# A change to a kernel

A Trainium2 kernel in raw Bass. Each change is traced through the code before it is run; then its result is given, and at the end why.

## The inputs

From the reference program:

~~~python
D_MODEL = 1024
BATCH = 1
SEQ = 1024
DEPTH = 1
DEC_BATCH = 8
DEC_SEQ = 4
PAST_LEN = 1024
PAGE_SIZE = 128
POOL_WIDTH = D_MODEL // 2
POOL_WINDOWS = (2, 4, 8, 16)
POOL_GROUP = POOL_WIDTH // len(POOL_WINDOWS)
POOL_HIST = max(POOL_WINDOWS) - 1
ATTN_WIDTH = D_MODEL - POOL_WIDTH
HEAD_DIM = 64
N_HEADS = ATTN_WIDTH // HEAD_DIM
IDX_HEADS = 4
IDX_DIM = 64
TOPK_MAX = 256
Q_BLOCK = 128
D_FF = 4 * D_MODEL
NORM_EPS = 1e-6
NEG_INF = -1e30
IN_SPLITS = (POOL_WIDTH, ATTN_WIDTH, ATTN_WIDTH, ATTN_WIDTH,
             IDX_HEADS * IDX_DIM, IDX_DIM, IDX_HEADS)
IN_WIDTH = sum(IN_SPLITS)
kernel_name = 'hymba_pool_dsa_hybrid_step'
_drawn_inputs = setup_inputs
def setup_inputs(seed: int = 0) -> dict:
    key = jax.random.key(seed)
    ks = jax.random.split(key, 20)
    n_pages = PAST_LEN // PAGE_SIZE
    n_used = DEC_BATCH * n_pages
    n_pool = (n_used * 5) // 4
    f32 = jnp.float32
    nrm = lambda k, s, sc=1.0: jax.random.normal(k, s, f32) * sc
    page_table = jax.random.permutation(ks[7], n_pool)[:n_used].reshape(DEC_BATCH, n_pages).astype(jnp.int32)
    return {
        'x_prompt': nrm(ks[0], (BATCH, SEQ, D_MODEL)),
        'x_sample': nrm(ks[1], (DEC_BATCH, DEC_SEQ, D_MODEL)),
        'cache_k': nrm(ks[2], (DEPTH, n_pool, PAGE_SIZE, N_HEADS, HEAD_DIM)),
        'cache_v': nrm(ks[3], (DEPTH, n_pool, PAGE_SIZE, N_HEADS, HEAD_DIM)),
        'cache_kidx': nrm(ks[4], (DEPTH, n_pool, PAGE_SIZE, IDX_DIM)),
        'state_pool': nrm(ks[5], (DEPTH, DEC_BATCH, POOL_HIST, POOL_WIDTH)),
        'page_table': page_table,
        'ln1': 1.0 + nrm(ks[8], (DEPTH, D_MODEL), 0.1),
        'w_in': nrm(ks[9], (DEPTH, D_MODEL, IN_WIDTH), D_MODEL ** -0.5),
        'w_pool': nrm(ks[10], (DEPTH, len(POOL_WINDOWS), POOL_GROUP, POOL_GROUP), POOL_GROUP ** -0.5),
        'pool_scale': 1.0 + nrm(ks[11], (DEPTH, POOL_WIDTH), 0.1),
        'w_out': nrm(ks[12], (DEPTH, D_MODEL, D_MODEL), D_MODEL ** -0.5),
        'ln2': 1.0 + nrm(ks[13], (DEPTH, D_MODEL), 0.1),
        'w_ff1': nrm(ks[14], (DEPTH, D_MODEL, D_FF), D_MODEL ** -0.5),
        'w_ff2': nrm(ks[15], (DEPTH, D_FF, D_MODEL), D_FF ** -0.5),
        'ln_f': 1.0 + nrm(ks[16], (D_MODEL,), 0.1),
    }
def setup_inputs(seed=0):
    import zlib
    import numpy as np
    out = dict(_drawn_inputs(seed))
    spreads = {}
    factors = {}
    for name, (base, spread) in spreads.items():
        noise = np.random.default_rng([zlib.crc32(name.encode()), seed]).standard_normal(out[name].shape)
        drawn = base * np.exp(spread * noise) if base else spread * noise
        out[name] = __import__('jax').numpy.asarray(drawn.astype(out[name].dtype))
    for name, factor in factors.items():
        out[name] = (out[name] * factor).astype(out[name].dtype)
    return out
~~~

## The kernel

This version passes the check below. Parts that the changes do not touch are left out, as marked.

~~~python
import concourse.bass as bass
from concourse import mybir
from contextlib import ExitStack
def hymba_pool_dsa_step(nc, x_prompt, x_sample, cache_k, cache_v, cache_kidx, state_pool, page_table,
                        ln1, w_in, w_pool, pool_scale, w_out, ln2, w_ff1, w_ff2, ln_f,
                        y_prompt, y_sample, k_prompt, v_prompt, kidx_prompt, pool_prompt,
                        k_sample, v_sample, kidx_sample, pool_sample):
    F = mybir.dt.float32
    R = mybir.dt.float32r
    I = mybir.dt.int32
    BF = mybir.dt.bfloat16
    U8 = mybir.dt.uint8
    ALU = mybir.AluOpType
    ACT = mybir.ActivationFunctionType
    P = 128
# ... lines 16 to 19 left out
    KC = D // P
# ... lines 21 to 29 left out
    DFF = w_ff1.shape[2]
# ... lines 31 to 35 left out
    TG = [(0, 384), (384, 384), (768, T - 768)]
# ... lines 37 to 56 left out
    N_OUT = 3 + 4 * C4
    N_FF = N_OUT + KC
    FG = 4
    NG = DFF // (FG * P)
    HT, ST, HK = T // 2, T // 4, KC // 2
    NPR = (DFF // P - FG) // 2
# ... lines 63 to 85 left out
    with ctx:
# ... lines 87 to 92 left out
        A_V = A_K + C4 * T * 4
        A_M = A_V + NT * AW * 4
        A_T = A_M + (moff[QB] + T) * 4
        A_W = A_T + KC * T * 4
# ... lines 97 to 170 left out
        HS = FG * T * 4
        hid_hi = [at(f"hid_hi{i}", A_V + 2 * i * HS, [P, FG, T], R) for i in range(2)]
        hid_lo = [at(f"hid_lo{i}", A_V + (2 * i + 1) * HS, [P, FG, T], R) for i in range(2)]
# ... lines 174 to 185 left out
        WB = KC * P * 4
        w_raw = [at(f"w_raw{s}", A_W + s * WB, [P, KC * P], F) for s in range(2)]
        w_hi = [at(f"w_hi{s}", A_W + (2 + s) * WB, [P, KC * P], R) for s in range(2)]
        w_lo = [at(f"w_lo{s}", A_W + (4 + s) * WB, [P, KC * P], R) for s in range(2)]
        u_sb = [at(f"u_sb{i}", A_W + (5 - i) * WB, [P, HT], F) for i in range(2)]
        wr = w_raw + [at(f"wr{2 + s}", A_W + (2 + s) * WB, [P, KC * P], F) for s in range(2)]
        wl_hi = [at(f"wl_hi{i}", A_X + 2 * i * WB, [P, KC * P], R) for i in range(FG)]
        wl_lo = [at(f"wl_lo{i}", A_X + (2 * i + 1) * WB, [P, KC * P], R) for i in range(FG)]
        ygT = at("ygT", A_X + XN, [P, KC, T], F)
# ... lines 195 to 200 stand in the diff
            size = n
            for s in shape[1:]:
                size *= s
            t = at(name, small[0], shape, dt)
            small[0] += (size + 15) // 16 * 16
            return t
        ident = sm("ident", [P, P])
        g1 = sm("g1", [P, KC])
        g2 = sm("g2", [P, KC])
        lnfc = sm("lnfc", [P, KC])
        pscale = sm("pscale", [P, C4])
# ... lines 212 to 214 left out
        wpool = sm("wpool", [P, C4, P])
        pages = sm("pages", [1, NB * NPG], I)
        ssq = sm("ssq", [P, NT])
        nrm = sm("nrm", [P, 5, NT])
# ... lines 219 to 224 stand in the diff
        rep = sm("rep", [NS, G, P])
        rdenb = at("rdenb", small[0], [P, 2, 4, DH], F)
        assert C4 * NB * (HIST + TS) >= 2 * 4 * DH
        rstd = at("rstd", small[0] - G * P * 4 + P * 4, [P, T], F)
        ext = sm("ext", [P, C4, NB, HIST + TS])
        rcnt = sm("rcnt", [P, C4, 16])
        cnt = sm("cnt", [P, NR])
        lim = sm("lim", [P, NR])
        lack = sm("lack", [P, NR])
        sgn = sm("sgn", [P, NR])
        c_a = sm("c_a", [P, NR])
        c_b = sm("c_b", [P, NR])
        cand = sm("cand", [P, NR], I)
        delta = sm("delta", [P, NR], I)
        thr = sm("thr", [P, NR])
        need = sm("need", [P, NR])
# ... lines 241 to 249 left out
        bank = [ctx.enter_context(nc.psum_tensor(f"bank{b}", [P, 512], F)) for b in range(8)]
        plan, uses = {}, [0] * 8
# ... lines 252 to 352 left out
        for gi in range(NG - 1):
# ... lines 354 to 368 left out
        def sem(name):
            return ctx.enter_context(nc.semaphore(name))
        full = [sem(f"bank{b}_full") for b in range(8)]
        free = [sem(f"bank{b}_free") for b in range(8)]
# ... lines 373 to 378 left out
        s_rs = sem("rstd_steps")
        s_xsc = sem("rows_scaled")
        s_hi = sem("norm_high")
        s_w = [sem(f"weights_loaded{s}") for s in range(2)]
        s_whi, s_wlo = sem("weights_high"), sem("weights_low")
        s_wpart = sem("weights_low_parts")
        s_kwz = sem("kiwi_padding")
        s_qhi, s_qlo, s_qst = sem("queries_high"), sem("queries_low"), sem("queries_doubled")
        s_kid, s_klo, s_kid_dma = sem("kidx_high"), sem("kidx_low"), sem("kidx_stacked")
        s_krow = [sem(f"krow_stored{s}") for s in range(2)]
# ... lines 389 to 413 left out
        s_pst = sem("pool_stored")
        s_phi = sem("pool_high")
# ... lines 416 to 421 stand in the diff
        s_ohi, s_olo = sem("attention_high"), sem("attention_low")
        s_pg = [sem(f"page_loaded{s}") for s in range(PS)]
# ... lines 424 to 436 left out
        s_fs, s_hh, s_fl = sem("mlp_square"), sem("hidden_high"), sem("hidden_low")
        s_t12, s_tf, s_th, s_tl = sem("half_gained"), sem("half_sums"), sem("half_sums_high"), sem("half_sums_low")
        s_raw = [sem(f"pair_weights{i}") for i in range(4)]
        s_ws_, s_shi, s_slo = sem("weight_sums"), sem("sum_high"), sem("sum_low")
# ... lines 441 to 447 left out
        def wait_full(eng, name):
            b, u = plan[name]
            eng.wait_ge(full[b], u + 1)
            return bank[b]
        def wait_evac(eng, name):
            b, u = plan[name]
            eng.wait_ge(free[b], u + 1)
        def begin(pe, name):
            b, u = plan[name]
            if u:
                pe.wait_ge(free[b], u)
            return bank[b]
        def fullof(name):
            return full[plan[name][0]]
        def freeof(name):
            return free[plan[name][0]]
        def w_load(sp, n):
# ... lines 465 to 467 left out
            if n < N_OUT:
                c0 = in_cols[n]
                w = min(P, w_in.shape[2] - c0)
                sp.dma_start(dst[:, :, 0:w], win[:, :, c0:c0 + w]).then_inc(s_w[n % 2], 16)
            else:
                c0 = P * (n - N_OUT)
                sp.dma_start(dst, wout[:, :, c0:c0 + P]).then_inc(s_w[n % 2], 16)
# ... lines 475 to 481 left out
        def _(sp):
# ... lines 483 to 527 left out
            def x_load(n):
                i = xslot[n]
                if C4 <= n < KC - 1:
                    wait_full(sp, ("proj", N_OUT + n - C4 + 1, 2))
# ... lines 532 to 534 left out
            def up_load(s, i, n0, back):
# ... lines 536 to 538 left out
                sp.dma_start(dst, wf1[s, i]).then_inc(s_w[n % 2], 16)
# ... lines 540 to 559 left out
            def down_load(s, i, n0, back):
# ... lines 561 to 563 left out
                sp.dma_start(dst, wf2[s, i]).then_inc(s_w[n % 2], 16)
            for i in range(2, FG):
                up_load(0, i, N_FF, 0)
            for pr in range(NPR):
                if pr == 0:
                    sp.wait_ge(s_wlo, N_FF + FG)
                elif pr == 1:
                    wait_full(sp, ("up", 2, 0))
                    wait_full(sp, ("up", 3, 0))
                else:
                    sp.wait_ge(s_slo, 7 * (pr - 1))
# ... lines 575 to 578 left out
            def hidden_load(gi):
# ... lines 580 to 582 left out
                if gi == 0:
                    for s in range(2):
                        wait_full(sp, ("P7", NPR - 1, s))
                    dst = hraw[0]
                else:
                    if gi < 3:
                        for s in range(2):
                            wait_full(sp, ("P3", NPR - 1, s))
# ... lines 591 to 611 left out
        def _(pool):
# ... lines 613 to 632 left out
            nc.gpsimd.memset(zero[:, :], 0.0).then_inc(s_ident, 1)
            zero_w = zero[:, 0:1].broadcast_to([P, KC * P])
            WQ = 4
# ... lines 636 to 661 left out
            nc.gpsimd.memset(w_raw[0][:, :].rearrange("p (k n) -> p k n", k=KC)[:, :, DI + IH:P], 0.0).then_inc(s_kwz, 1)
# ... lines 663 to 673 left out
            for g in range(3):
                wait_evac(pool, ("proj", 0, g))
                wait_evac(pool, ("proj", 1, g))
# ... lines 677 to 718 left out
            def pool_part(c, i):
                src, es = chunk[c][:, :], ext[:, c]
                cur, ecur = (src, es) if i == 0 else (pwork[(i - 1) % 2][:, :], ew[:, (i - 1) % 2])
                if i == 0:
# ... lines 723 to 727 left out
                    for g in range(3):
                        wait_evac(pool, ("proj", N_U + c, g))
# ... lines 730 to 766 left out
            def mask_sum(j):
                v, r, n = rows_of(j)
                pool.wait_ge(s_mrk, j - ranked[0])
                nc.gpsimd.tensor_tensor(cum[0:r, 0:n], cum[0:r, 0:n], flag[0:r, 0:n], ALU.add).then_inc(s_msum, 1)
                pool.wait_ge(s_msum, j - ranked[0])
                dst = v if j < QB else smask_r[0:r, 0:n]
                nc.gpsimd.tensor_scalar(dst, cum[0:r, 0:n], -NEG, NEG, ALU.mult, ALU.add).then_inc(s_mask, 1)
# ... lines 774 to 794 left out
            nc.gpsimd.memset(ones[:, :], 1.0).then_inc(s_one, 1)
            for n in range(N_OUT + KM + 2, N_FF):
                proj_split(n)
# ... lines 798 to 804 stand in the diff
                nc.gpsimd.tensor_tensor(w_lo[n[0] % 2][:, :], w_raw[n[0] % 2][:, :],
                                        w_hi[n[0] % 2][:, :].bitcast(F), ALU.subtract).then_inc(s_wlo, 1)
            def block_no(n):
                return n, 16 * (n // 2 + 1), (WQ - 1) * N_FF + n + 1
            def after_tile(name):
                b, u = plan[name]
                return full[b], u + 1
            for i in range(FG):
                if i == 1:
                    pool.wait_ge(s_nl, 2 * KC)
                ff_split(block_no(N_FF + i), after_tile(("proj", N_FF + i - 2, 2)) if i < 2 else after_tile(("up", i - 2, 2)))
            def a_part(pr, c, h):
                return wr[2 * (pr % 2) + c][:, P * HK * h:P * HK * (h + 1)].rearrange("p (k n) -> p k n", k=HK)
            def sum_low(pr, i, src):
# ... lines 819 to 821 left out
                nc.gpsimd.tensor_tensor(hn_lo[:, 0:HK, c], src, hn_hi[:, 0:HK, c].bitcast(F), ALU.subtract).then_inc(s_slo, 1)
            for pr in range(NPR):
# ... lines 824 to 829 left out
                pool.wait_ge(s_slo, 7 * pr + 2)
                nc.gpsimd.tensor_tensor(a21, a22, a21, ALU.subtract).then_inc(s_ws_, 1)
                pool.wait_ge(s_ws_, 4 * pr + 2)
                nc.gpsimd.tensor_tensor(a11, a21, a11, ALU.add).then_inc(s_ws_, 1)
                sum_low(pr, 2, a21)
                pool.wait_ge(s_ws_, 4 * pr + 3)
                pool.wait_ge(s_slo, 7 * pr + 3)
# ... lines 837 to 841 left out
            pool.wait_ge(s_slo, 7 * NPR)
            for gi in range(NG - 1):
                for i in range(FG):
                    low = None
                    if gi == 0 and i < 2:
                        last, low = (s_slo, 7 * NPR), (s_cmb, 10 * NPR - (4 if i == 0 else 0))
                    elif i < 2:
                        last = after_tile(("dn", gi - 1, 2 * (i + 2) + 1, 2))
                    else:
                        last = after_tile(("dn", gi, 2 * (i - 2) + 1, 2))
                    ff_split(block_no(N_FF + FG + FG * gi + i), last, low)
            n0 = N_FF + FG + FG * (NG - 1)
            wait_full(pool, ("dn", NG - 2, 3, 2))
            for i in range(FG):
                n = n0 + i
                pool.wait_ge(s_w[n % 2], 16 * (n // 2 + 1))
                nc.gpsimd.tensor_tensor(wl_hi[i][:, :], w_raw[n % 2][:, :], zero_w, ALU.add).then_inc(s_whi, 1)
                pool.wait_ge(s_whi, (WQ - 1) * N_FF + n + 1)
                nc.gpsimd.tensor_tensor(wl_lo[i][:, :], w_raw[n % 2][:, :], wl_hi[i][:, :].bitcast(F),
                                        ALU.subtract).then_inc(s_wlo, 1)
            wait_full(pool, ("dn", NG - 2, KC - 1, 2))
            nc.gpsimd.memset(ysq[:, T:NT * P], 0.0).then_inc(s_ypad, 1)
        @block.scalar
        def _(act):
# ... lines 866 to 868 left out
            nc.scalar.activation(ws[:, 0:1], zero[:, 0:1], ACT.Sqrt).then_inc(s_tab, 1)
# ... lines 870 to 891 left out
            def evac(name, dst, src):
                wait_full(act, name)
                nc.scalar.activation(dst, src, ACT.Copy).then_inc(freeof(name), 1)
# ... lines 895 to 921 left out
            for g in range(3):
                wait_evac(act, ("proj", 0, g))
                wait_evac(act, ("proj", 1, g))
            wait_full(act, "hist")
            qh = qst[:, 0].rearrange("p (c u) n -> p c u n", u=2)
            for u in range(2):
                r = slice(DI * u, DI * u + DI)
                nc.scalar.activation(qh[r, :, u, :], qiT[r, 0:2, RT:NP], ACT.Copy).then_inc(s_qhi, 1)
# ... lines 930 to 933 left out
            for g in range(3):
                wait_evac(act, ("proj", 2, g))
            nc.scalar.activation(kst[0:DI, :], qiT[0:DI, 2, 0:NP], ACT.Copy).then_inc(s_kid, 1)
# ... lines 937 to 985 left out
            def proj_count(n, dst, rows_dst=None):
                for g, (t0, w) in enumerate(TG):
                    b = plan[("proj", n, g)][0]
                    if N_U <= n < N_V:
                        c = n - N_U
                        wait_full(act, ("proj", n, g))
                        nc.scalar.activation(pooled[:, c, t0:t0 + w], bank[b][:, 0:w], ACT.Copy, scale=float(2 << c)).then_inc(s_uw, 1)
# ... lines 993 to 1031 left out
            for c in range(C4):
# ... lines 1033 to 1037 left out
                    k_rows_free(C4 - 1)
                    proj_count(N_Q, qT[:, 0, :], krow[:, (C4 - 1) % 2])
                    k_rows_store(C4 - 1)
# ... lines 1041 to 1046 stand in the diff
                    nc.scalar.activation(cc_hi[:, c, t0:t0 + w], ps[:, 0:w], ACT.Identity,
                                         scale=pscale[:, c:c + 1]).then_inc(s_phi, 1)
            def pT_out(i):
                for hf in range(n_half(heads[i][0])):
                    if on_act(i, hf):
# ... lines 1052 to 1056 left out
                        evac(name, probT[:, i % 2, 512 * hf:512 * hf + w], bank[plan[name][0]][:, 0:w])
            def exps(u):
                for i in (2 * u, 2 * u + 1):
                    j, h = heads[i]
                    act.wait_ge(s_nm, i + 1)
                    nc.scalar.activation(prob[:, i % 4, 0:P * (j + 1)], prob[:, i % 4, 0:P * (j + 1)], ACT.Exp,
                                         bias=nmx[:, i % 4:i % 4 + 1], scale=DH ** -0.5,
                                         accum_out=den[:, j % 2, h:h + 1]).then_inc(s_exp, 1)
            def o_share(q):
# ... lines 1066 to 1069 left out
                nc.scalar.activation(onorm[:, q % 2, :, :], v[:, :, 1, :], ACT.Copy).then_inc(s_osh, 1)
            def o_high(q):
                j, half = q // 2, q % 2
                wait_evac(act, ("o", q))
                nc.scalar.activation(cc_hi[:, C4 + 2 * half:C4 + 2 * half + 2, P * j:P * j + P], onorm[:, q % 2, :, :],
                                     ACT.Copy).then_inc(s_ohi, 1)
# ... lines 1076 to 1118 left out
            def soT_out(g):
                name = ("soT", g)
                ps = wait_full(act, name)
                for c in range(C4):
                    for u in range(2):
                        src = ps[:, :].rearrange("p (c j h q) -> p c j h q", c=C4, j=BG, h=H)
                        dst = sampT[DH * u:DH * u + DH, c, BG * TS * g:BG * TS * (g + 1)]
                        nc.scalar.activation(dst.rearrange("p (j q) -> p j q", j=BG),
                                             src[DH * u:DH * u + DH, c, :, 2 * c + u, :], ACT.Copy).then_inc(
                                                 freeof(name) if 2 * c + u == 2 * C4 - 1 else s_sT, 1)
            nc.scalar.activation(ws[:, 0:1], ssq[:, 0:1], ACT.Sqrt)
            def h_square(x):
                m, (t0, w) = x[0], TG[x[1]]
                w = min(w, NP - t0)
                wait_evac(act, ("proj", N_OUT + m, x[1]))
# ... lines 1134 to 1178 left out
            def square(q):
                i, g = first_tiles[q]
                wait_evac(act, ("up", i, g))
                store(i, *TG[g])
            def half_gain(k):
                nc.scalar.activation(t_f["T4"][:, k, :], acc[:, k, HT:T], ACT.Identity, scale=g2[:, k:k + 1]).then_inc(s_t12, 1)
            def half_high(k):
                for i, n in enumerate(("T3", "T1", "T2", "T4")):
                    act.wait_ge(s_tf, 4 * k + i + 1)
                    nc.scalar.activation(t_hi[n][:, k, :], t_f[n][:, k, :], ACT.Copy).then_inc(s_th, 1)
            def sum_high(blk):
# ... lines 1190 to 1192 left out
                else:
                    wait_full(act, ("up", 3, 2))
                c = slice(HT + P * (blk % 4), HT + P * (blk % 4) + P)
                part, half, sums = ((0, 0, 0), (1, 0, 1), (1, 0, 2), (0, 0, 3), (0, 1, 0), (1, 1, 0), (1, 0, 4))[i]
                act.wait_ge(s_raw[2 * (pr % 2) + part], 16 * (pr // 2 + 1))
                if sums:
# ... lines 1199 to 1204 stand in the diff
                    for s in range(2):
                        wait_full(act, ("P6", NPR - 1, s))
                elif gi == 1:
                    act.wait_ge(s_fl, FG)
                else:
                    wait_full(act, ("dn", gi - 2, KC - 1, 2))
                for k in ks:
                    act.wait_ge(s_hd[2 * slot + k // 2], 16 * (gi // 2 + 1))
                    nc.scalar.activation(hid_hi[slot][:, k, :], src[:, k, :], ACT.Copy).then_inc(s_hh, 1)
# ... lines 1214 to 1216 left out
            half_high(0)
            for q in range(3):
# ... lines 1219 to 1227 stand in the diff
            for blk in range(4):
                sum_high(blk)
            for q in range(9, 12):
                square(q)
            for n in range(7 * NPR):
                pr, name = n // 7, PRODS[n % 7]
                if n + 4 < 7 * NPR:
                    sum_high(n + 4)
                if name == "P1":
                    if pr:
                        act.wait_ge(s_cmb, 10 * pr - 4)
                    for s in range(2):
# ... lines 1240 to 1245 stand in the diff
                    store(FG + 2 * pr + QUADS[name][1], HT * QUADS[name][2], HT)
            for gi in range(1, NG):
# ... lines 1248 to 1255 left out
            for q, (g, i, m) in enumerate(last_tiles):
                e, (t0, w) = 2 * i + m, TG[g]
# ... lines 1258 to 1278 left out
        def _(dve):
# ... lines 1280 to 1291 left out
            def stats(i):
                c = slice(*TT[i])
                dve.wait_ge(s_sq, TT[i][1])
                nc.vector.tensor_scalar(nrm[:, 0, c], ssq[:, c], 1.0 / D, EPS, ALU.mult, ALU.add).then_inc(s_ms, 1)
# ... lines 1296 to 1310 left out
            def mean(name, g):
                ps = wait_full(dve, name)
                n = 2 if name == ("hs", 2) else 3
                if n == 2:
                    nc.vector.tensor_scalar(nrm[0:NS, 0, NT - 1:NT], ps[0:NS, 2:3], 1.0 / D, EPS, ALU.mult,
                                            ALU.add).then_inc(s_hmean, 1)
                    dve.wait_ge(s_hmean, 1)
                nc.vector.tensor_scalar(nrm[:, 0, TT[g][0]:TT[g][0] + n], ps[:, 0:n], 1.0 / D, EPS, ALU.mult,
                                        ALU.add).then_inc(freeof(name), 1)
                nms[0] += 1
# ... lines 1321 to 1366 left out
            def scores_sum(entries):
                for j, h, hf, c, w in entries:
# ... lines 1369 to 1373 left out
                    else:
# ... lines 1375 to 1377 left out
                        nc.vector.scalar_tensor_tensor(dst, bank[plan[name][0]][:, 0:w], wq[:, j, h:h + 1], dst,
                                                       ALU.mult, ALU.add).then_inc(freeof(name), 1)
# ... lines 1380 to 1415 left out
            def search_round(it):
# ... lines 1417 to 1420 left out
                for i in range(ND):
# ... lines 1422 to 1424 left out
                    nc.vector.tensor_scalar(junk[0:r, i % 2, 0:n], v, cand[0:r, i:i + 1].bitcast(F), 0.0,
                                            ALU.is_lt, ALU.add, accum_out=cnt[0:r, i:i + 1]).then_inc(s_bs, 1)
# ... lines 1427 to 1466 left out
            def mask(j, part):
# ... lines 1468 to 1487 left out
                if part == 4:
                    nc.vector.tensor_scalar(v, cum[0:r, 0:n], -NEG, NEG, ALU.mult, ALU.add).then_inc(s_mask, 1)
# ... lines 1490 to 1501 left out
            def masked(name, dst, mask, w, m):
                ps = wait_full(dve, name)
                nc.vector.tensor_tensor_reduce(out=dst, in0=ps[:, 0:w], in1=mask, scale=1.0, scalar=-3.0e38,
                                               op0=ALU.add, op1=ALU.max, accum_out=m).then_inc(freeof(name), 1)
# ... lines 1506 to 1536 left out
            def shares(q):
                j, half = q // 2, q % 2
                dve.wait_ge(s_exp, 4 * q + 4)
                nc.vector.reciprocal(rden[:, j % 2, 4 * half:4 * half + 4], den[:, j % 2, 4 * half:4 * half + 4]).then_inc(s_rd, 1)
                rds[0] += 1
# ... lines 1542 to 1546 left out
                nc.vector.tensor_tensor(onorm[:, q % 2, :, :], v[:, :, 0, :], onorm[:, q % 2, :, :], ALU.mult).then_inc(freeof(name), 1)
            logits(0)
            logits(1)
# ... lines 1550 to 1560 stand in the diff
                        mask(j + ranked[0] + 1, c)
            o_norm(NU // 2 - 1)
            def s_logits(g):
                for i in range(3):
                    w = 512 if i < 2 else NS
                    masked(("sqk", g, i), sprob[:, g, 512 * i:512 * i + w], zero[:, 0:1].broadcast_to([P, w]), w,
# ... lines 1567 to 1597 left out
            def h_add(x):
# ... lines 1599 to 1601 left out
                dve.wait_ge(s_sqd, sq_order.index(x) + 1)
# ... lines 1603 to 1605 left out
                nc.vector.tensor_tensor(v, v, sqt[a % 2][:, 0:w], ALU.add).then_inc(s_sqa, 1)
# ... lines 1607 to 1610 left out
            def h_low(g):
                t0, w = TG[g]
# ... lines 1613 to 1615 left out
                                                   hn_hi[:, k, t0:t0 + w].bitcast(F), ALU.mult, ALU.subtract).then_inc(s_nl, 1)
            def root_columns(g):
                if g:
# ... lines 1619 to 1624 stand in the diff
                if v_upto[t] == G * NPG and v_upto[t - 1] < G * NPG:
                    s_norm(1)
                if m == KC - 1 and g == 1:
                    mean(("hs", 0), 0)
                    newton(slice(*TT[0]))
                if m == KC - 1 and g < 2:
# ... lines 1631 to 1637 stand in the diff
                nc.vector.tensor_copy(smp_sb[:, 512 * i:512 * i + 512], ps[:, :]).then_inc(freeof(("smp", i)), 1)
            ps = wait_full(dve, "smpT")
            wait_evac(dve, ("proj", N_FF - 1, 2))
            nc.vector.tensor_tensor(acc[:, :, NP:T], ps[:, 0:KC * NS].rearrange("p (k t) -> p k t", t=NS), acc[:, :, NP:T],
                                    ALU.add).then_inc(freeof("smpT"), 1)
            dve.wait_ge(s_sqs, 1)
            nc.vector.tensor_reduce(sqacc[:, NP:T], sqs[:, :, :].rearrange("p k t -> p t k"), mybir.AxisListType.X,
                                    ALU.add).then_inc(s_sqa, 1)
            root_columns(1)
            h_low(2)
            mean(("hs", 2), 2)
# ... lines 1649 to 1657 left out
            def first_out(q):
                i, g = first_tiles[q]
                name, (t0, w) = ("up", i, g), TG[g]
                wait_evac(dve, ("R", g))
                ps = wait_full(dve, name)
                read_out(ps, t0, w, 0, True).then_inc(freeof(name), 1)
                outs[0] += 1
            def half_sums(k):
# ... lines 1666 to 1670 left out
                nc.vector.scalar_tensor_tensor(t_f["T2"][:, k, :], acc[:, k, 0:HT], a, t_f["T3"][:, k, :], ALU.mult, ALU.add).then_inc(s_tf, 1)
# ... lines 1672 to 1678 left out
            def quad_out(pr, name, h):
                for s in range(2):
                    dve.wait_ge(s_cmb, 10 * pr + {"P5": 3, "P2": 5, "P4": 7, "P3": 9}[name] + s)
# ... lines 1682 to 1684 left out
            def combine(pr, name):
                c1, u24, u3 = [[u_sb[i][:, ST * s:ST * s + ST] for s in range(2)] for i in range(3)]
                if name == "P6":
                    for s in range(2):
                        wait_evac(dve, ("P1", pr, s))
                        ps = wait_full(dve, ("P6", pr, s))
                        nc.vector.tensor_tensor(u24[s], ps[:, 0:ST], c1[s], ALU.add).then_inc(freeof(("P6", pr, s)), 1)
                    for s in range(2):
                        wait_evac(dve, ("P6", pr, s))
                        ps = wait_full(dve, ("P7", pr, s))
                        nc.vector.tensor_tensor(u3[s], ps[:, 0:ST], u24[s], ALU.add).then_inc(freeof(("P7", pr, s)), 1)
# ... lines 1696 to 1704 left out
                if name in ("P2", "P4", "P3"):
                    other = {"P2": c1, "P4": u3, "P3": u24}[name]
                    for s in range(2):
                        ps = wait_full(dve, (name, pr, s))
                        nc.vector.tensor_tensor(ps[:, 0:ST], other[s], ps[:, 0:ST], ALU.add).then_inc(s_cmb, 1)
                if name in QUADS:
                    quad_out(pr, name, QUADS[name][2])
            def hidden_low(gi, ks):
                src, slot = hraw[0 if gi == 0 else 1 + gi % 2], gi % 2
                if gi == 0:
                    for s in range(2):
                        wait_full(dve, ("P5", NPR - 1, s))
                for k in ks:
                    dve.wait_ge(s_hh, FG * gi + k + 1)
                    nc.vector.tensor_tensor(hid_lo[slot][:, k, :], src[:, k, :], hid_hi[slot][:, k, :].bitcast(F),
                                            ALU.subtract).then_inc(s_fl, 1)
            half_sums(0)
# ... lines 1722 to 1732 stand in the diff
            first_out(7)
            half_low(2)
            first_out(8)
            half_low(3)
            for q in range(9, 12):
                first_out(q)
            for pr in range(NPR):
                for name in PRODS[2:]:
                    if pr == NPR - 1 and name in ("P4", "P3"):
                        hidden_low(0, range(2) if name == "P4" else range(2, FG))
                    combine(pr, name)
            for gi in range(NG - 1):
                for m in range(KC):
                    if m in (3, 5):
                        hidden_low(gi + 1, range(m - 3, m - 1))
                    for g, (t0, w) in enumerate(TG):
                        ps = wait_full(dve, ("dn", gi, m, g))
                        v = acc[:, m, t0:t0 + w]
                        nc.vector.tensor_tensor(v, ps[:, 0:w], v, ALU.add).then_inc(freeof(("dn", gi, m, g)), 1)
            def y_add(q):
# ... lines 1753 to 1758 left out
                nc.vector.tensor_tensor(v, v, ysqt[:, q % 2, 0:w], ALU.add).then_inc(s_ysa, 1)
# ... lines 1760 to 1764 left out
            for q, (g, i, m) in enumerate(last_tiles):
# ... lines 1766 to 1770 left out
                nc.vector.tensor_tensor(v, ps[:, 0:w], v, ALU.add).then_inc(freeof(("last", q)), 1)
# ... lines 1772 to 1782 left out
        def _(pe):
            pe.wait_ge(s_ident, 6 + IH)
            def mm(out, lhsT, rhs, start, stop):
                return nc.tensor.matmul(out, lhsT, rhs, start=start, stop=stop)
            def norm_T(i):
                a, b_ = TT[i]
                pe.wait_ge(s_xsc, b_)
                for k in range(KC):
# ... lines 1791 to 1794 left out
                    last.then_inc(fullof(("xT", 1, i, k)), 1)
# ... lines 1796 to 1799 left out
            def proj_tile(n, g, by_k=False):
                wh = w_hi[n % 2][:, :].rearrange("p (k n) -> p k n", k=KC)
                wl = w_lo[n % 2][:, :].rearrange("p (k n) -> p k n", k=KC)
                t0, w = TG[g]
                ps = begin(pe, ("proj", n, g))
                for k in range(KC):
                    if by_k:
                        wait_evac(pe, ("xT", 1, g, k))
                    last = three(ps[:, 0:w], wh[:, k, :], wl[:, k, :], xn_hi[:, k, t0:t0 + w], xn_lo[:, k, t0:t0 + w],
                                 k == 0, k == KC - 1)
                last.then_inc(fullof(("proj", n, g)), 1)
            def proj(n, rows_src=None):
                pe.wait_ge(s_wlo, n + 1)
                for g in range(3):
                    proj_tile(n, g)
# ... lines 1815 to 1823 stand in the diff
                    last = nc.tensor.transpose(ps[0:rows[t], P * (t - a):P * (t - a) + P],
                                               src[:, P * t:P * t + rows[t]], ident[:, :])
                last.then_inc(fullof(("rows", n, i)), 1)
            norm_T(0)
            for q, (n, g) in enumerate(head_tiles):
# ... lines 1829 to 1834 left out
            ps = begin(pe, "hist")
# ... lines 1836 to 1842 left out
            def kidx_T(b):
# ... lines 1844 to 1848 left out
                last.then_inc(fullof(("kidxT", b)), 1)
# ... lines 1850 to 1868 left out
            def prompt_scores(entries):
                for j, h, hf, c, w in entries:
# ... lines 1871 to 1874 left out
                    mm(ps[:, 0:w], qst[:, 1, h, t0:t0 + P], kst[:, c:c + w], False, True).then_inc(fullof(name), 1)
# ... lines 1876 to 1899 left out
            for i in range(3):
                w = 512 if i < 2 else NS
                ps = begin(pe, ("ssum", i))
                mm(ps[0:NS, 0:w], hsum[:, :], srel[:, 512 * i:512 * i + w], True, True).then_inc(fullof(("ssum", i)), 1)
            def u_rows(c):
                for g in range(3):
                    wait_evac(pe, ("proj", N_U + c, g))
                ps = begin(pe, "utail") if c == 0 else bank[plan["utail"][0]]
                last = nc.tensor.transpose(ps[0:UT, P * c:P * c + P], chunk[c][:, 16 + T - UT:16 + T], ident[:, :])
                last.then_inc(s_ut if c < C4 - 1 else fullof("utail"), 1)
# ... lines 1910 to 1918 left out
            for c in range(C4):
                pe.wait_ge(s_pooled, c + 1)
                for g, (t0, w) in enumerate(TG):
                    name = ("pool", c, g)
                    ps = begin(pe, name)
                    mm(ps[:, 0:w], wpool[:, c, :], pooled[:, c, t0:t0 + w], True, True).then_inc(fullof(name), 1)
            def qk(u, halves=(0, 1)):
                j, c = units[u]
                for hf in [x for x in halves if x < n_half(j)]:
                    w = min(512, P * (j + 1) - 512 * hf)
                    for e in range(2):
# ... lines 1930 to 1932 left out
                        mm(ps[:, 0:w], qT[r0:r0 + DH, c, P * j:P * j + P],
                           kT[r0:r0 + DH, c, 512 * hf:512 * hf + w], True, True).then_inc(fullof(name), 1)
            def p_T(i):
                j, h = heads[i]
                pe.wait_ge(s_exp, i + 1)
                for hf in range(n_half(j)):
# ... lines 1939 to 1942 left out
                    last.then_inc(fullof(("pT", i, hf)), 1)
# ... lines 1944 to 1957 left out
            def spread_T(q):
# ... lines 1959 to 1964 left out
                last.then_inc(fullof(("o", q)), 1)
            for c in range(C4):
                for g in range(3):
                    wait_evac(pe, ("proj", N_Q + c, g))
# ... lines 1969 to 2021 left out
            def sp_T(g):
                pe.wait_ge(s_exp, len(heads) + g + 1)
                for i in range(3):
# ... lines 2025 to 2029 left out
                    last.then_inc(fullof(("spT", g, i)), 1)
            def s_pv_(i):
# ... lines 2032 to 2043 left out
                if p == NPG - 1:
# ... lines 2045 to 2047 left out
                    last.then_inc(fullof(name), 1)
            def so_T(g):
# ... lines 2050 to 2053 left out
                last.then_inc(fullof(("soT", g)), 1)
            def out_tile(m, g, part):
                n, (t0, w) = N_OUT + m, TG[g]
                wh = w_hi[n % 2][:, :].rearrange("p (k n) -> p k n", k=KC)
                wl = w_lo[n % 2][:, :].rearrange("p (k n) -> p k n", k=KC)
# ... lines 2059 to 2076 left out
                if part == 1:
                    last.then_inc(fullof(("proj", n, g)), 1)
            def h_sums(g):
                ps = begin(pe, ("hs", g))
                pe.wait_ge(s_one, 1)
                pe.wait_ge(s_sqa, sq_adds.index((KC - 1, g)) + (1 if g < 2 else 2))
                for t in range(*TT[g]):
                    last = mm(ps[0:rows[t], t - 3 * g:t - 3 * g + 1], sqacc[:, P * t:P * t + rows[t]], ones[:, 0:1], True, True)
                last.then_inc(fullof(("hs", g)), 1)
            def root_T(g):
# ... lines 2087 to 2092 left out
                last.then_inc(fullof(("R", g)), 1)
# ... lines 2094 to 2123 left out
            def sample_out():
                wait_evac(pe, ("soT", G - 1))
                pe.wait_ge(s_watt, 16)
                for i in range(2):
# ... lines 2128 to 2130 left out
                    last.then_inc(fullof(("smp", i)), 1)
            def sample_out_T():
# ... lines 2133 to 2141 left out
                last.then_inc(fullof("smpT"), 1)
            def up_tile(n, i, g):
                wh = w_hi[n % 2][:, :].rearrange("p (k n) -> p k n", k=KC)
                wl = w_lo[n % 2][:, :].rearrange("p (k n) -> p k n", k=KC)
# ... lines 2146 to 2150 left out
                last.then_inc(fullof(("up", i, g)), 1)
            halves = {"P1": (hn_hi[:, 0:HK, 0:HT], hn_lo[:, 0:HK, 0:HT]), "P2": (hn_hi[:, HK:KC, 0:HT], hn_lo[:, HK:KC, 0:HT]),
                      "P3": (hn_hi[:, HK:KC, HT:T], hn_lo[:, HK:KC, HT:T])}
            for n in ("T1", "T2", "T3", "T4"):
                halves[{"T1": "P5", "T2": "P6", "T3": "P7", "T4": "P4"}[n]] = (t_hi[n][:, :, :], t_lo[n][:, :, :])
            def product(pr, i):
                name, blk = PRODS[i], 7 * pr + i
                c = slice(HT + P * (blk % 4), HT + P * (blk % 4) + P)
                wh, wl = hn_hi[:, 0:HK, c], hn_lo[:, 0:HK, c]
                bh, bl = halves[name]
                pe.wait_ge(s_slo, blk + 1)
                for s in range(2):
                    ps = begin(pe, (name, pr, s))
                    v = slice(ST * s, ST * s + ST)
                    for k in range(HK):
                        last = three(ps[:, 0:ST], wh[:, k, :], wl[:, k, :], bh[:, k, v], bl[:, k, v],
                                     k == 0, k == HK - 1)
# ... lines 2168 to 2180 stand in the diff
                                last = three(ps[:, 0:w], wh[:, k, P * m:P * m + P], wl[:, k, P * m:P * m + P],
                                             hid_hi[slot][:, k, t0:t0 + w], hid_lo[slot][:, k, t0:t0 + w],
                                             k == 0, k == FG - 1)
                            last.then_inc(fullof(("dn", gi, 2 * i + m, g)), 1)
            for i, g in first_tiles:
                pe.wait_ge(s_wlo, N_FF + i + 1)
                if i == 0:
                    pe.wait_ge(s_nl, KC * (g + 1))
                up_tile(N_FF + i, i, g)
# ... lines 2190 to 2206 left out
            def y_sums(g):
# ... lines 2208 to 2212 left out
                last.then_inc(fullof(("ssqy", g)), 1)
            def y_T(t, i):
# ... lines 2215 to 2219 left out
                last.then_inc(fullof(("yT", t, i)), 1)
            n0 = N_FF + FG + FG * (NG - 1)
            slot = (NG - 1) % 2
            pe.wait_ge(s_fl, FG * NG)
            for q, (g, i, m) in enumerate(last_tiles):
# ... lines 2225 to 2232 left out
                wh = wl_hi[i][:, :].rearrange("p (k n) -> p k n", k=FG)
                wl = wl_lo[i][:, :].rearrange("p (k n) -> p k n", k=FG)
# ... lines 2235 to 2237 left out
                last.then_inc(fullof(("last", q)), 1)
# ... lines 2239 to 2269 left out
~~~

## The check

Each version is built for the chip and then run in the instruction-level simulator with its race detector on. The run must end, and the outputs must be finite and agree with the reference within bounds. A version can fail by a data race, a semaphore race, a deadlock, NaN or inf, wrong values, a read of memory that it has not written, or a refusal by the build. The simulator fills memory that was never written with NaN and refuses most reads of bytes that still belong to an earlier tile.

## Change 1, to the kernel above

~~~diff
--- before.py
+++ after.py
@@ -195,6 +195,7 @@
         assert 2 * FG * WB <= XN
         ysqt = at("ysqt", A_W + 2 * WB, [P, 2, TG[0][1]], F)
         ysq = at("ysq", A_W + 4 * WB, [P, NT * P], F)
+        act_high = (N_FF + 2, N_FF + 3, N_FF + FG + 1,)
         small = [A_S]
         def sm(name, shape, dt=F):
             n = 4 if dt in (F, I) else 2
@@ -219,6 +220,7 @@
         wq = sm("wq", [P, NT, IH])
         ws = sm("ws", [P, 1])
         zero = sm("zero", [P, 1])
+        one = sm("one", [P, 1])
         hsum = sm("hsum", [P, NS])
         ones = at("ones", small[0], [P, P], F)
         rep_r = at("rep_r", small[0], [NS, G, P], R)
@@ -416,6 +418,7 @@
         s_nm = sem("negated_max")
         s_exp = sem("exp_done")
         s_rd = sem("denominator")
+        s_exp_on = sem("exponential_loaded")
         s_rb = sem("denominator_spread")
         s_pvu = sem("unit_values_done")
         s_osh = sem("attention_shares")
@@ -798,7 +801,8 @@
             def ff_split(n, last_use, low_use=None):
                 pool.wait_ge(s_w[n[0] % 2], n[1])
                 pool.wait_ge(*last_use)
-                nc.gpsimd.tensor_tensor(w_hi[n[0] % 2][:, :], w_raw[n[0] % 2][:, :], zero_w, ALU.add).then_inc(s_whi, 1)
+                if n[0] not in act_high:
+                    nc.gpsimd.tensor_tensor(w_hi[n[0] % 2][:, :], w_raw[n[0] % 2][:, :], zero_w, ALU.add).then_inc(s_whi, 1)
                 pool.wait_ge(s_whi, n[2])
                 if low_use is not None:
                     pool.wait_ge(*low_use)
@@ -1041,6 +1045,7 @@
                 else:
                     proj_count(N_Q + c, qT[:, c, :])
             act.wait_ge(s_psc, C4)
+            nc.scalar.activation(one[:, :], zero[:, :], ACT.Exp).then_inc(s_exp_on, 1)
             for c in range(C4):
                 for g, (t0, w) in enumerate(TG):
                     ps = wait_full(act, ("pool", c, g))
@@ -1199,6 +1204,13 @@
                     act.wait_ge(s_ws_, 4 * pr + sums)
                 src = wr[2 * (pr % 2) + part][:, P * HK * half:P * HK * (half + 1)].rearrange("p (k n) -> p k n", k=HK)
                 nc.scalar.activation(hn_hi[:, 0:HK, c], src, ACT.Copy).then_inc(s_shi, 1)
+            def w_high(n, tile=None):
+                act.wait_ge(s_w[n % 2], 16 * (n // 2 + 1))
+                if tile is not None:
+                    wait_full(act, tile)
+                else:
+                    act.wait_ge(s_slo, 7 * NPR)
+                nc.scalar.activation(w_hi[n % 2][:, :], w_raw[n % 2][:, :], ACT.Copy).then_inc(s_whi, 1)
             def hidden_high(gi, ks=range(FG)):
                 src, slot = hraw[0 if gi == 0 else 1 + gi % 2], gi % 2
                 if gi == 0:
@@ -1219,9 +1231,11 @@
                 square(q)
             half_high(1)
             square(3)
+            w_high(N_FF + 2, ("up", 0, 2))
+            square(4)
+            w_high(N_FF + 3, ("up", 1, 2))
+            square(5)
             half_high(2)
-            square(4)
-            square(5)
             half_high(3)
             for q in range(6, 9):
                 square(q)
@@ -1240,6 +1254,8 @@
                         evac(("P1", pr, s), u_sb[0][:, ST * s:ST * s + ST], bank[plan[("P1", pr, s)][0]][:, 0:ST])
                 if n >= 7 * NPR - 4 and name in ("P5", "P4"):
                     hidden_high(0, range(2) if name == "P5" else range(2, FG))
+                    if name == "P4":
+                        w_high(N_FF + FG + 1)
                 if name in QUADS:
                     for s in range(2):
                         wait_evac(act, (name, pr, s))
@@ -1550,11 +1566,11 @@
             for u, (j, c) in enumerate(units):
                 pT_out(2 * u)
                 pT_out(2 * u + 1)
+                if c % 2 == 1:
+                    shares(u // 2)
                 if u + 2 < NU:
                     logits(u + 2)
-                if c % 2 == 1:
-                    shares(u // 2)
-                elif u >= 2:
+                if c % 2 == 0 and u >= 2:
                     o_norm(u // 2 - 1)
                 if j + ranked[0] + 1 <= QB:
                     if c < 3:
@@ -1619,6 +1635,8 @@
                     wait_full(dve, ("R", g - 1))
                 nc.vector.tensor_copy(rootb[:, :, :], nrm[:, 4, slice(*TT[g])].unsqueeze(2).broadcast_to([P, 3, P])).then_inc(s_hb, 1)
             for t, (m, g) in enumerate(v_tiles):
+                if m == KC - 1 and g == 2:
+                    mean(("hs", 1), 1)
                 h_adds(m, g)
                 if v_upto[t] == NPG:
                     s_norm(0)
@@ -1631,7 +1649,6 @@
                     h_low(g)
                 if m == KC - 1 and g == 1:
                     root_columns(0)
-            mean(("hs", 1), 1)
             newton(slice(*TT[1]))
             for i in range(2):
                 ps = wait_full(dve, ("smp", i))
@@ -1722,11 +1739,10 @@
             for q in range(3):
                 first_out(q)
             half_sums(1)
-            first_out(3)
+            for q in range(3, 6):
+                first_out(q)
             half_sums(2)
-            first_out(4)
             half_low(0)
-            first_out(5)
             half_sums(3)
             first_out(6)
             half_low(1)
@@ -1815,9 +1831,8 @@
                     if rows_src is not None:
                         to_rows(n - 1, rows_src, g)
             def to_rows(n, src, i):
-                if i == 0:
-                    for g in range(3):
-                        wait_evac(pe, ("proj", n, g))
+                for g in ((0, 1), (2,), ())[i]:
+                    wait_evac(pe, ("proj", n, g))
                 a, b_ = TB[i]
                 ps = begin(pe, ("rows", n, i))
                 for t in range(a, b_):
@@ -2168,13 +2183,28 @@
                     last.then_inc(fullof((name, pr, s)), 1)
             def down(gi):
                 slot = gi % 2
-                pe.wait_ge(s_fl, FG * (gi + 1))
+                if gi:
+                    pe.wait_ge(s_fl, FG * (gi + 1))
                 for i in range(FG):
                     n = N_FF + FG + FG * gi + i
                     pe.wait_ge(s_wlo, n + 1)
                     wh = w_hi[n % 2][:, :].rearrange("p (k n) -> p k n", k=FG)
                     wl = w_lo[n % 2][:, :].rearrange("p (k n) -> p k n", k=FG)
-                    for m in range(2):
+                    if gi == 0 and i == 0:
+                        for k in range(FG):
+                            pe.wait_ge(s_hh, k + 1)
+                            for g, (t0, w) in enumerate(TG):
+                                ps = bank[plan[("dn", 0, 0, g)][0]] if k else begin(pe, ("dn", 0, 0, g))
+                                mm(ps[:, 0:w], wh[:, k, 0:P], hid_hi[slot][:, k, t0:t0 + w], k == 0, False)
+                                mm(ps[:, 0:w], wl[:, k, 0:P], hid_hi[slot][:, k, t0:t0 + w], False, False)
+                        for k in range(FG):
+                            pe.wait_ge(s_fl, k + 1)
+                            for g, (t0, w) in enumerate(TG):
+                                ps = bank[plan[("dn", 0, 0, g)][0]]
+                                last = mm(ps[:, 0:w], wh[:, k, 0:P], hid_lo[slot][:, k, t0:t0 + w], False, k == FG - 1)
+                                if k == FG - 1:
+                                    last.then_inc(fullof(("dn", 0, 0, g)), 1)
+                    for m in range(1 if gi == 0 and i == 0 else 0, 2):
                         for g, (t0, w) in enumerate(TG):
                             ps = begin(pe, ("dn", gi, 2 * i + m, g))
                             for k in range(FG):
~~~

### Trace

1. The diff in order.
 - `act_high` is a tuple of block numbers: N_FF+2, N_FF+3, N_FF+FG+1.
 - `one` [P,1] and semaphore `s_exp_on` are new.
 - `ff_split` (Pool) skips the high write for those blocks.
 - Scalar gains an Exp of `zero` into `one`.
 - Scalar gains `w_high`: it writes `w_hi[n % 2]` and increments `s_whi`.
 - Scalar calls `w_high` for N_FF+2 and N_FF+3 among the squares; `half_high(2)` moves after `square(5)`.
 - Scalar calls `w_high(N_FF + FG + 1)` at the last P4.
 - Vector issues `shares` before `logits`.
 - `mean(("hs", 1), 1)` moves into the tile loop.
 - Vector reorders `first_out(3..5)`, `half_sums(2)`, `half_low(0)`.
 - TensorE `to_rows` waits per row group.
 - `down(0)` starts block 0, m=0 with the high products and waits `s_hh` then `s_fl` by k.

2. Constants. D=1024 gives KC=8; the attention width 512 gives C4=4; N_OUT=3+16=19; N_FF=27; FG=4; NG=8; NPR=(32-4)/2=14. `act_high` is (29, 30, 32). Slots are 1, 0, 0. The Pool target is 3*27+n+1: 109 for n=27, 110 for 28, 111 for 29, 112 for 30, 113 for 31, 114 for 32.

3. Exp preload. `one` is written only and read nowhere printed, and `zero` is written by Pool long before; Scalar already reads `zero` into `ws`. The [P,1] tile adds 16 bytes. `s_exp_on` has no waiter. Closed.

4. `w_high(29, ("up",0,2))`. It waits s_w[1] ≥ 16*(14+1)=240 and the full of up(0,2), the same two conditions Pool has through `block_no` and `after_tile(("up", 0, 2))`. `w_hi[1]` was last read by block 27, whose closing tile is up(0,2). Can its increment of `s_whi` come before Pool's for block 28, so that Pool's wait for 110 is met falsely? Scalar has passed `square(0)` to `square(3)`, each with `wait_evac(act, ("up", i, g))`. Four distinct first tiles cannot all have i=0, since there are only three g. One therefore has i ≥ 1, and TensorE issued it after `pe.wait_ge(s_wlo, N_FF + i + 1)`, at least 29. Only Pool adds to `s_wlo`, so block 28's low, and its high before it, are done. The chain Pool, TensorE, Vector, Scalar closes it: 110 is there before Scalar makes it 111.

5. `w_high(30, ("up",1,2))`. Both increments come from Scalar's FIFO, after 111. Pool's low of 30 waits 112. The next Pool high, block 31, comes after that wait. Target values up to 112 have one producer each.

6. Can this placement hang? Vector issues `first_out(3)` to `(5)` with no Scalar result of this stretch needed on the printed lines; up(1,2) is a TensorE tile. `half_high(2)` needs `half_sums(2)`, which Vector issues after `first_out(5)`; Scalar reaches it after `square(5)`. `half_low(0)` needs `half_high(0)`, far earlier. No cycle shows; the waits inside `read_out` are left out.

7. `w_high(32)`. `tile` is None, so it waits s_w[0] ≥ 16*(16+1)=272 and `s_slo` ≥ 98. Slot 0 of `w_hi` is at A_W+2*WB, the bytes of `wr[2]`, used by the odd pair pr=13. All `sum_low` reads are in `s_slo` 98 and Scalar's own `sum_high` reads precede those, so the memory write is safe.

8. The count of that increment. Pool runs `pool.wait_ge(s_slo, 7 * NPR)`, then `ff_split` of 31: it waits s_w[1], then `s_slo` 98, issues `tensor_tensor(w_hi[1], ...).then_inc(s_whi, 1)`, then `pool.wait_ge(s_whi, 113)`. `s_whi` stands at 112. Block 32 is next, with a wait for 114. Scalar's `w_high(32)` also starts from `s_slo` 98 and s_w[0]. Does anything put it after Pool's high of 31, as step 4 found for block 29?
 - `hidden_high(0, range(2, FG))` waits `("P6", NPR-1, s)` and `s_hd`, none of which comes from Pool's block 31.
 - The P4 branch before it contains only Scalar work; TensorE's last products need `s_slo` at most 98.
 - No first tile or `dn` tile lies between; the first `dn` tile waits `s_wlo` ≥ 32 but Scalar does not wait for it.
 - The load of block 32 fills `w_raw[0]`, a different buffer from block 31's `w_raw[1]`; the waits in `down_load` are left out, though the slot rule gives no need for block 31's high.

9. Consequence. With 112 in the semaphore, Scalar's increment can make 113 while Pool's high of 31 is still running or not issued. Then Pool's wait for 113 is met by the wrong producer, and the low of 31 reads `w_hi[1]` without its write being ordered. With Pool's increment first, the wait is met by the right one. The wait therefore has two possible incrementers from unordered engines. The Trainium skill states that the engines run in parallel and synchronise only through semaphores, so queue position does not help. The second wait for 31, `s_cmb` ≥ 136, stands after the `s_whi` wait and repairs no ordering with the high.

10. Other places. `shares(u//2)` for u=2q+1 waits `s_exp` 4q+4, which is heads up to 2u+1; where Vector's `pT_out` copies a tile, those exponentials were needed by `pT_out` just before, and elsewhere `exps(u)` waits `s_nm` from `logits(u)`, issued two units earlier, so putting it ahead of `logits` closes.

11. `to_rows`. TG spans are 0-383, 384-767, 768 on. If TB follows 512-column banks, the first group needs columns below 512 (g 0 and 1), the next reaches g 2, and the third is covered by the earlier waits.

12. `down(0)`. The three g groups of (0,0) sit in separate banks, each started by k==0 and stopped at the last low product, so the PSUM zero-region rule of the Trainium skill (start clears a whole bank) is kept. `s_hh` k+1 and `s_fl` k+1 cover each k before it is read, and later m use all four.

13. `mean(("hs",1),1)` before the (7,2) add needs TensorE's `h_sums(1)` to be issued without that add; `h_sums(1)` waits only the (7,1) entry, but its place in TensorE's order is left out. No failure is shown.

14. Forecast. The weak spot is the shared `s_whi` at 113 versus 114: Scalar's block 32 and Pool's block 31 start from the same condition with no edge between. Blocks 29 and 30 are ordered, this one is not. A detector should report a semaphore race there, ahead of any wrong value.

Verdict before the run: it fails with a semaphore race (chance of passing: 14 in 100).

### Result

The version failed with a semaphore race.

~~~text
SemaphoreRace: Activation (I-5351) increments semaphore 137:weights_high from 113 to 114 and is not ordered after Pool (I-2962)'s wait for it >= 113, which can be met by Pool (I-2960) (incremented it to 113) and also by this update: on hardware the wait may pass after either.
~~~

## Trying a fix

Steps 8 and 9 found this fault: I-5351 is Scalar's `w_high(32)`, I-2960 Pool's high of block 31, I-2962 Pool's wait for 113. A repair must order the update to 114 after the one to 113; a wait in `w_high` does so for every block.

~~~diff
--- before.py
+++ after.py
@@ -1207,4 +1207,5 @@
             def w_high(n, tile=None):
                 act.wait_ge(s_w[n % 2], 16 * (n // 2 + 1))
+                act.wait_ge(s_whi, 3 * N_FF + n)
                 if tile is not None:
                     wait_full(act, tile)
~~~

The new waits are for 110, 111 and 113, one below each Scalar update, so the update to 114 follows the increments that Pool's wait for 113 counts. Pool's high of block 31 needs only `s_w[1]` and `s_slo` 98, neither of which seems to need a later Scalar step, so no cycle is expected. A second fault in the moved `mean` or in left-out waits remains possible, but is less likely than a pass. Chance of passing: 82 in 100.

The patched version passed the check.

The run confirms that the added wait removes the reported race in the simulator; the patched version was not run on a chip. It cures the fault but gives up any overlap of Scalar's high of block 32 with Pool's high of 31. The waits for blocks 29 and 30 repeat order already there, and no run tested them alone. "neither of which seems to need a later Scalar step" rests on left-out load waits. No other place had to be mended for the pass. "A repair must order the update to 114 after the one to 113" is too strict: a separate semaphore for Scalar's highs, with Pool's targets recounted, would also leave Pool's wait for 113 with one producer.

## Why change 1 failed

Here, where every increment of `s_whi` is 1, an increment that a wait does not count must follow either that wait or the increments it counts: the message shows the first missing, and the patch supplies the second. Before the change, Pool's own queue and waits numbered these highs.

Harm on a chip is not shown: each Q7 core takes its share of block 31's high before its share of the low, on the same partitions, and no run tested that same-core read without the wait.

The trace in hindsight. Steps 7 to 9 decided it. Step 9 goes further than shown: it treats the low of 31 as reading an unordered write, although both instructions stand in Pool's queue on the same partitions; the run shows the ambiguous wait, not a stale read. Step 4's ordering of block 29 fits, since the message names only block 32. Steps 6, 11 and 13 rested on left-out lines and said so. Step 12's "separate banks" rests on the left-out `plan`, and step 10's "needed by `pT_out` just before" on Vector's left-out `pT_out`, and neither step said so. The patched version passes with those places unchanged, apart from the added wait in `w_high`, so none of them fails in the simulator; the pass does not by itself show the reason that step 10 gives.

To carry over. When part of a counted sequence moves to another engine but keeps the shared semaphore, check each new increment against every `>=` wait that does not count it: it is safe if it is ordered after that wait, or after the increments which that wait counts; here block 29 had such an order, block 30 followed block 29's increment in Scalar's own queue, and block 32 had neither order for Pool's wait for 113.
